# A change to a kernel

A Trainium2 kernel in Tile. Each change is traced through the code before it is run; then its result is given, and at the end why.

## The inputs

From the reference program:

~~~python
D_MODEL = 1024
BATCH = 1
SEQ = 1024
DEPTH = 2
GRID_W = 64
ROPE_BASE = 10000.0
EPS = 1e-6
Q_BLOCK = 128
N_GROUPS = 4
GROUP_W = D_MODEL // N_GROUPS
MIX_W = N_GROUPS * GROUP_W
A_HEADS = 4
A_NOPE = 64
A_ROPE = 32
A_VDIM = GROUP_W // A_HEADS
A_Q_LORA = 192
A_KV_LORA = 128
A_COLS = A_Q_LORA + A_KV_LORA + A_ROPE
B_HEADS = 4
B_KV_HEADS = 2
B_HDIM = GROUP_W // B_HEADS
B_COLS = (B_HEADS + 2 * B_KV_HEADS) * B_HDIM
C_HEADS = 4
C_HDIM = GROUP_W // C_HEADS
C_NGROUPS = 2
C_STATE = 64
C_CHUNK = 128
C_XBC = GROUP_W + 2 * C_NGROUPS * C_STATE
C_COLS = GROUP_W + C_XBC + 2 * C_HEADS
D_HEADS = 4
D_HDIM = GROUP_W // D_HEADS
D_CHUNK = 64
D_QKV = 3 * GROUP_W
D_COLS = D_QKV + GROUP_W + 4 * D_HEADS
IN_COLS = A_COLS + B_COLS + C_COLS + D_COLS
CONV_W = 3
D_FF = 2816
FFN_CONV_W = 3
kernel_name = "bidir_hybrid_parallel_heads_mla_gqa_ssd_deltanet"
_drawn_inputs = setup_inputs
def setup_inputs(seed: int = 0) -> dict:
    key = jax.random.key(seed)
    ks = iter(jax.random.split(key, 40))
    nrm = lambda shape, scale: jax.random.normal(next(ks), shape, jnp.float32) * scale
    gain = lambda shape: 1.0 + nrm(shape, 0.05)
    log_a = lambda h: jnp.log(jax.random.uniform(next(ks), (DEPTH, 2, h), jnp.float32, 1.0, 16.0))
    def dt_bias(h):
        dt = jnp.exp(jax.random.uniform(next(ks), (DEPTH, 2, h), jnp.float32, math.log(1e-3), math.log(1e-1)))
        return dt + jnp.log(-jnp.expm1(-dt))
    return {
        "x": nrm((BATCH, SEQ, D_MODEL), 1.0),
        "pre_mix_norm": gain((DEPTH, D_MODEL)),
        "w_in": nrm((DEPTH, D_MODEL, IN_COLS), D_MODEL ** -0.5),
        "a_q_norm": gain((DEPTH, A_Q_LORA)),
        "a_w_uq": nrm((DEPTH, A_Q_LORA, A_HEADS * (A_NOPE + A_ROPE)), A_Q_LORA ** -0.5),
        "a_kv_norm": gain((DEPTH, A_KV_LORA)),
        "a_w_ukv": nrm((DEPTH, A_KV_LORA, A_HEADS * (A_NOPE + A_VDIM)), A_KV_LORA ** -0.5),
        "a_out_norm": gain((DEPTH, GROUP_W)),
        "b_q_norm": gain((DEPTH, B_HDIM)),
        "b_k_norm": gain((DEPTH, B_HDIM)),
        "b_out_norm": gain((DEPTH, GROUP_W)),
        "c_conv_w": nrm((DEPTH, CONV_W, C_XBC), CONV_W ** -0.5),
        "c_conv_b": nrm((DEPTH, C_XBC), 0.02),
        "c_a_log": log_a(C_HEADS),
        "c_dt_bias": dt_bias(C_HEADS),
        "c_d_skip": 1.0 + nrm((DEPTH, C_HEADS), 0.1),
        "c_out_norm": gain((DEPTH, GROUP_W)),
        "d_conv_w": nrm((DEPTH, CONV_W, D_QKV), CONV_W ** -0.5),
        "d_a_log": log_a(D_HEADS),
        "d_dt_bias": dt_bias(D_HEADS),
        "d_out_norm": gain((DEPTH, D_HDIM)),
        "w_out": nrm((DEPTH, MIX_W, D_MODEL), MIX_W ** -0.5),
        "post_mix_norm": gain((DEPTH, D_MODEL)),
        "pre_ffn_norm": gain((DEPTH, D_MODEL)),
        "f_w_in": nrm((DEPTH, D_MODEL, 2 * D_FF), D_MODEL ** -0.5),
        "f_conv_w": nrm((DEPTH, FFN_CONV_W, 2 * D_FF), FFN_CONV_W ** -0.5),
        "f_conv_b": nrm((DEPTH, 2 * D_FF), 0.02),
        "f_w_out": nrm((DEPTH, D_FF, D_MODEL), D_FF ** -0.5),
        "post_ffn_norm": gain((DEPTH, D_MODEL)),
    }
def setup_inputs(seed=0):
    import zlib
    import numpy as np
    out = dict(_drawn_inputs(seed))
    spreads = {}
    factors = {}
    for name, (base, spread) in spreads.items():
        noise = np.random.default_rng([zlib.crc32(name.encode()), seed]).standard_normal(out[name].shape)
        drawn = base * np.exp(spread * noise) if base else spread * noise
        out[name] = __import__('jax').numpy.asarray(drawn.astype(out[name].dtype))
    for name, factor in factors.items():
        out[name] = (out[name] * factor).astype(out[name].dtype)
    return out
~~~

## The kernel

This version passes the check below. Parts that the changes do not touch are left out, as marked.

~~~python
import math
from contextlib import ExitStack, contextmanager
import numpy as np
import concourse.bass as bass
import concourse.tile as tile
from concourse import mybir
from concourse.masks import make_identity
F32 = mybir.dt.float32
F32R = mybir.dt.float32r
I32 = mybir.dt.int32
BF16 = mybir.dt.bfloat16
AF = mybir.ActivationFunctionType
ALU = mybir.AluOpType
AX = mybir.AxisListType
PSUM = bass.MemoryType.PSUM
DRAM = bass.MemoryType.DRAM
EPS = 1e-6
IN_A, IN_B, IN_ZC, IN_XBC, IN_DT, IN_QKV, IN_ZD, IN_AB = 0, 352, 864, 1120, 1632, 1640, 2408, 2664
N_MASK = 8 * 128 + 2 * 64 + 2 * 64 + 64
N_ROPE = 8 * (32 + 32 + 64 + 64)
DM = 1024
L = 1024
NT = 8
NK = 8
D_FF = 2816
NFF = D_FF // 128
class Trunk:
    def __init__(self, tc, ctx):
        self.tc = tc
        self.nc = tc.nc
        self.ctx = ctx
        self.uid = 0
    def nm(self, s):
        self.uid += 1
        return f"{s}_{self.uid}"
    def pool(self, stack, name, bufs=1, **kw):
        return stack.enter_context(self.tc.tile_pool(name=name, bufs=bufs, reuse_waits="tile", **kw)
                                   if "space" not in kw else
                                   self.tc.tile_pool(name=name, bufs=bufs, **kw))
    def t(self, pool, shape, dt, tag, **kw):
        return pool.tile(shape, dt, tag=tag, name=self.nm(tag), **kw)
    def setup(self, n4=33, n2=12, n1=24):
        nc = self.nc
        self.n4, self.n2, self.n1 = n4, n2, n1
        self.cst = self.pool(self.ctx, "cst")
        self.mem = self.pool(self.ctx, "mem")
        self.sml = self.pool(self.ctx, "sml", bufs=4)
        self.dr = self.pool(self.ctx, "dr", bufs=2, space=DRAM)
        self.ident = self.t(self.cst, [128, 128], F32, "ident")
        make_identity(nc, self.ident)
    def load_consts(self, masks, rope):
        nc = self.nc
        m = self.t(self.cst, [128, N_MASK], F32, "masks")
        nc.sync.dma_start(m, masks)
        self.mask = [m[:, i * 128:(i + 1) * 128] for i in range(8)]
        o = 8 * 128
        self.lmask = m[:, o:o + 128].rearrange("p (d i) -> p d i", d=2)
        self.half = [m[:, o + 128:o + 192], m[:, o + 192:o + 256]]
        self.ones = m[:, o + 256:o + 320]
        self.rope_src = rope
    def load_rope_a(self):
        a = self.s2([128, 512], nm="ropeA")
        self.nc.gpsimd.dma_start(a, self.rope_src[:, 0:512])
        self.cosA = a[:, 0:256].rearrange("p (t c) -> p t c", t=8)
        self.sinA = a[:, 256:512].rearrange("p (t c) -> p t c", t=8)
    def load_rope_b(self):
        b = self.s4([128, 1024], nm="ropeB")
        self.nc.gpsimd.dma_start(b, self.rope_src[:, 512:1536])
        self.cosB = b[:, 0:512].rearrange("p (t c) -> p t c", t=8)
        self.sinB = b[:, 512:1024].rearrange("p (t c) -> p t c", t=8)
    def s4(self, shape, dt=F32, nm="s4"):
        return self.mem.tile(shape, dt, tag="s4", name=self.nm(nm), bufs=self.n4)
    def s2(self, shape, dt=F32, nm="s2"):
        return self.mem.tile(shape, dt, tag="s2", name=self.nm(nm), bufs=self.n2)
    def s1(self, shape, dt=F32, nm="s1"):
        return self.mem.tile(shape, dt, tag="s1", name=self.nm(nm), bufs=self.n1)
    @contextmanager
    def psum(self, **bufs):
        with self.tc.tile_pool(name=self.nm("ps"), bufs=1, space=PSUM, reuse_waits="tile") as pool:
            old = getattr(self, "ps", None), getattr(self, "psb", None)
            self.ps, self.psb = pool, bufs
            yield
            self.ps, self.psb = old
    def pst(self, tag, shape):
        return self.ps.tile(shape, F32, tag=tag, name=self.nm(tag), bufs=self.psb[tag])
    def p2(self, shape):
        return self.pst("p2", shape)
    def p1(self, shape):
        return self.pst("p1", shape)
    def pt(self, shape):
        return self.pst("pt", shape)
    def sc(self, shape):
        return self.pst("sc", shape)
    def split(self, hi, lo, src, eng=None):
        nc = self.nc
        nc.scalar.activation(out=hi, in_=src, func=AF.Copy)
        (eng or nc.vector).tensor_tensor(lo, src, hi.bitcast(F32), op=ALU.subtract)
    def rstd(self, ss, inv_n, eps, n=1):
        nc = self.nc
        m = 1 if n == 1 else 8 if n <= 8 else 48
        a, y, u = (self.t(self.sml, [128, m], F32, f"rs{m}", bufs=(16 if m == 1 else 8 if m == 8 else 4))[:, :n] for _ in range(3))
        nc.vector.tensor_scalar(a, ss, inv_n, eps, op0=ALU.mult, op1=ALU.add)
        nc.vector.tensor_scalar(y.bitcast(I32), a.bitcast(I32), 1, None, op0=ALU.logical_shift_right)
        nc.vector.tensor_scalar(y.bitcast(I32), y.bitcast(I32), -1, 0x5F3759DF, op0=ALU.mult, op1=ALU.add)
        for _ in range(3):
            if n == 1:
                nc.vector.scalar_tensor_tensor(u, y, a, y, op0=ALU.mult, op1=ALU.mult)
            else:
                nc.vector.tensor_tensor(u, y, y, op=ALU.mult)
                nc.vector.tensor_tensor(u, u, a, op=ALU.mult)
            nc.vector.tensor_scalar(u, u, -0.5, 1.5, op0=ALU.mult, op1=ALU.add)
            nc.vector.tensor_tensor(y, y, u, op=ALU.mult)
        return y
    def bcast_row(self, vec):
        g = self.s4([128, vec.shape[-1]], nm="gain")
        self.nc.sync.dma_start(g, vec.unsqueeze(0).to_broadcast([128, vec.shape[-1]]))
        return g
    def sumsq(self, src):
        ss = self.t(self.sml, [128, 1], F32, "ss")
        junk = self.mem.tile([128, DM], BF16, tag="s2", name=self.nm("junk"), bufs=self.n2)
        self.nc.scalar.activation(out=junk[:, :src.shape[-1]], in_=src, func=AF.Square, accum_out=ss)
        return ss
    def h_mov(self, p, k, h):
        return self.hT[p][h][k // 2][:, k % 2, :]
    def h_sta(self, p, k, i):
        return self.hT[p][i // 4][k // 2][:, k % 2, (i % 4) * 128:(i % 4 + 1) * 128]
    def prenorm(self, xt, gain):
        r = self.rstd(self.sumsq(xt), 1.0 / DM, EPS)
        hn = self.s4([128, DM], nm="hn")
        self.nc.vector.scalar_tensor_tensor(hn, xt, r, gain, op0=ALU.mult, op1=ALU.mult)
        return hn
# ... lines 132 to 146 left out
    def postnorm(self, i, y, x_in, gain, x_out, fresh=False):
        nc = self.nc
        r = self.rstd(self.sumsq(y), 1.0 / DM, EPS)
        xr = self.s4([128, DM], nm="xr")
        nc.sync.dma_start(xr, x_in[i])
        yn = self.s4([128, DM], nm="yn") if fresh else y
        nc.vector.scalar_tensor_tensor(yn, y, r, gain, op0=ALU.mult, op1=ALU.mult)
        nc.gpsimd.tensor_tensor(xr, xr, yn, op=ALU.add)
        nc.sync.dma_start(x_out[i], xr)
        return xr
    def skew(self, n, *stages):
        state = {}
        for step in range(n + len(stages) - 1):
            for k, fn in enumerate(stages):
                i = step - k
                if 0 <= i < n:
                    state[i] = fn(i, state.get(i))
            yield
    def drain(self, gen):
        for _ in gen:
            pass
    def load_T(self, w, c0, eng=None):
        tiles = []
        for kh in range(2):
            raw = self.t(self.mem, [128, 4, 128], F32, "raw", bufs=5)
            self.nc.sync.dma_start(raw, w[kh * 512:(kh + 1) * 512, c0:c0 + 128].rearrange("(k p) c -> p k c", p=128))
            wh = self.mem.tile([128, 4, 128], F32R, tag="s2", name=self.nm("wh"), bufs=self.n2)
            wl = self.mem.tile([128, 4, 128], F32R, tag="s2", name=self.nm("wl"), bufs=self.n2)
            self.split(wh, wl, raw, eng)
            tiles.append((wh, wl))
        return tiles
    def gemm_T(self, tiles, halves_apart=False):
        nc = self.nc
        pm = self.p2([128, L])
        for hs in (((0,), (1,)) if halves_apart else ((0, 1),)):
            for k in range(NK):
                wh, wl = tiles[k // 4]
                for s, p, a, b in ((wh, 0, k == 0, False), (wh, 1, False, False), (wl, 0, False, k == 7)):
                    for h in hs:
                        nc.tensor.matmul(pm[:, h * 512:(h + 1) * 512], s[:, k % 4, :], self.h_mov(p, k, h), start=a, stop=b)
        return pm
# ... lines 188 to 200 left out
    def ffn_first(self, l, P):
        self.ffn_w = self.load_T(P["f_w_in"][l], 0)
    def ffn(self, l, P, tail):
        nc = self.nc
        w_in, w_out = P["f_w_in"][l], P["f_w_out"][l]
        G = 2
        NG = NFF // G
        acc = [None] * NT
        cw = self.t(self.cst, [128, 4, 2 * NFF], F32, "cw", bufs=1)
# ... lines 210 to 214 left out
        def side(pm, fi):
            y = self.s4([128, L], nm="cy")
            self.conv(y, pm, *(cw[:, j, fi:fi + 1] for j in range(4)))
            return y
        def post_gate(f, pm):
            y = side(pm, f)
            for h in range(2):
                hs = slice(h * 512, (h + 1) * 512)
                th = self.s2([128, 512], nm="th")
                nc.scalar.activation(out=th, in_=y[:, hs], func=AF.Tanh)
                nc.vector.scalar_tensor_tensor(y[:, hs], th, 1.0, y[:, hs], op0=ALU.add, op1=ALU.mult)
            gate[f] = y
        def post_up(f, pm):
            y = side(pm, NFF + f)
            g = gate.pop(f)
            nc.vector.tensor_tensor(y, y, g, op=ALU.mult)
            gh, gl = [], []
            for c in range(4):
                a, b = self.s1([128, 256], F32R, "gh"), self.s1([128, 256], F32R, "gl")
                self.split(a, b, y[:, c * 256:(c + 1) * 256])
                gh.append(a)
                gl.append(b)
            gT[f] = gh, gl
        def load_out(f):
            wh = self.s4([128, DM], F32R, "owh")
            wl = self.s4([128, DM], F32R, "owl")
            for c in range(2):
                cs = slice(c * 512, (c + 1) * 512)
                raw = self.t(self.mem, [128, 512], F32, "raw", bufs=5)
                nc.sync.dma_start(raw, w_out[f * 128:(f + 1) * 128, cs])
                self.split(wh[:, cs], wl[:, cs], raw)
            wT[f] = wh, wl
# ... lines 247 to 277 left out
    def conv(self, y, p, w0, w1, w2, b=None):
        nc = self.nc
        n = p.shape[-1]
        if b is None:
            nc.scalar.activation(out=y, in_=p, func=AF.Copy, scale=w1)
        else:
            nc.scalar.activation(out=y, in_=p, func=AF.Identity, scale=w1, bias=b)
        nc.vector.scalar_tensor_tensor(y[:, 1:], p[:, :n - 1], w0, y[:, 1:], op0=ALU.mult, op1=ALU.add)
        nc.vector.scalar_tensor_tensor(y[:, :n - 1], p[:, 1:], w2, y[:, :n - 1], op0=ALU.mult, op1=ALU.add)
def shape_consts():
# ... lines 288 to 290 left out
    same = (t // 64) == (i // 64)
# ... lines 292 to 297 left out
    for rot in (32, 64):
        row = np.repeat(np.arange(16), 64).astype(np.float32)
        col = np.tile(np.arange(64), 16).astype(np.float32)
# ... lines 301 to 305 left out
        sgn = np.tile(np.repeat(np.array([-1.0, 1.0], np.float32), rot // 4), 2)
# ... lines 307 to 309 left out
def bc(ap, axis, n):
    ap = ap.unsqueeze(axis)
    shape = list(ap.shape)
    shape[axis] = n
    return ap.to_broadcast(shape)
class Mix(Trunk):
    def par(self, shape, tag):
        return self.mem.tile(shape, F32, tag="par_" + tag, name=self.nm(tag), bufs=1)
# ... lines 318 to 347 left out
    def silu_inplace(self, y, th):
        nc = self.nc
        nc.scalar.activation(out=th, in_=y, func=AF.Tanh)
        nc.vector.scalar_tensor_tensor(y, th, 1.0, y, op0=ALU.add, op1=ALU.mult)
    def transposed(self, src, sink, n=128):
        for c in range(2):
            pt = self.pt([128, 4, 128])
            for t in range(4):
                self.nc.tensor.transpose(pt[:n, t, :], src(4 * c + t), self.ident)
            sink(c, pt[:n])
# ... lines 358 to 372 left out
    def nat_step(self, wt, i, evac):
        n = wt[0][0].shape[-1]
        po = self.p1([128, 512])[:, :n]
        for k in range(NK):
            for a, b in ((0, 0), (0, 1), (1, 0)):
                self.nc.tensor.matmul(po, self.h_sta(a, k, i), wt[k][b], start=(k == 0 and a == 0 and b == 0), stop=(k == 7 and a == 1))
        evac(i, po)
    def begin(self, l, P):
        w = P["w_in"][l]
        dram = lambda n, s: self.dr.tile(s, F32, name=self.nm(n), tag=n)
        self.pa_d, self.pb_d, self.z_d = dram("pa_d", [L, 352]), dram("pb_d", [L, 512]), dram("z_d", [L, 512])
        self.k_d, self.v_d, self.qT_d = dram("k_d", [L, 256]), dram("v_d", [L, 256]), dram("qT_d", [2, 128, L])
        self.xs_d, self.bn_d, self.bt_d = dram("xs_d", [L, 256]), dram("bn_d", [L, 128]), dram("bt_d", [128, L])
        self.ct_d = dram("ct_d", [8, 128, 2, 128])
        self.params(l, P)
        self.gin = self.par([128, 8, 24], "gin")
        self.wA = self.nat_load(w, [(IN_A, 352), (IN_DT, 8), (IN_AB, 16)])
        self.kT, self.qT = [None, None], [None, None]
    def step_a(self, i):
        nc = self.nc
        def evac(i, po):
            e = self.s2([128, 512], nm="pa")
            nc.scalar.activation(out=e[:, :376], in_=po, func=AF.Copy)
            nc.gpsimd.tensor_copy(self.gin[:, i, :], e[:, 352:376])
            nc.sync.dma_start(self.pa_d[i * 128:(i + 1) * 128, :], e[:, :352])
        self.nat_step(self.wA, i, evac)
# ... lines 399 to 401 left out
        def ev_b(i, po, o):
            e = self.s1([128, 256], nm="pb")
            nc.scalar.activation(out=e, in_=po, func=AF.Copy)
            nc.sync.dma_start(self.pb_d[i * 128:(i + 1) * 128, o:o + 256], e)
        def ev_z(i, po, o):
            th = self.s1([128, 256], nm="zth")
            nc.scalar.activation(out=th, in_=po, func=AF.Tanh, scale=0.5)
            nc.vector.scalar_tensor_tensor(th, th, 1.0, po, op0=ALU.add, op1=ALU.mult)
            nc.sync.dma_start(self.z_d[i * 128:(i + 1) * 128, o:o + 256], th)
# ... lines 411 to 420 left out
    def T_jobs(self, l, P):
        w = P["w_in"][l]
        jobs = []
        for typ, hp in ((1, 0), (0, 0), (1, 1), (0, 1), (2, 0), (2, 1)):
            jobs.append((w, IN_QKV + (typ * 2 + hp) * 128, lambda pm, typ=typ, hp=hp: self.d_tile(typ, hp, pm)))
        for j in (2, 3, 0, 1):
            jobs.append((w, IN_XBC + j * 128, lambda pm, j=j: self.c_tile(j, pm)))
        return jobs
# ... lines 429 to 442 left out
        def norm(c, p):
            sq = th[:, c * 512:(c + 1) * 512]
            p2 = p.rearrange("p t (h c) -> p (t h) c", h=2)
            nc.scalar.activation(out=sq.rearrange("p (a c) -> p a c", c=64), in_=p2, func=AF.Square)
            ss = self.t(self.sml, [128, 8], F32, "ss8")
            nc.vector.tensor_reduce(out=ss, in_=sq.rearrange("p (a c) -> p a c", c=64), axis=AX.X, op=ALU.add)
            r = self.rstd(ss, 1.0, 1e-6, 8)
            if typ == 0:
                nc.vector.tensor_scalar(r, r, 0.125, None, op0=ALU.mult)
            nc.vector.tensor_tensor(nt[:, 4 * c:4 * c + 4, :].rearrange("p t (h c) -> p (t h) c", h=2), p2, bc(r, 2, 64), op=ALU.mult)
# ... lines 453 to 544 left out
    def mixer_c(self, o_d):
# ... lines 546 to 549 left out
        S = lambda c, d: Sin[c // 4][:, c % 4, d]
        v.memset(S(0, 0), 0.0)
        v.memset(S(7, 1), 0.0)
        def load(c):
            xs = self.s1([128, 4, 64], nm="xs")
            nc.sync.dma_start(xs.rearrange("p h c -> p (h c)"), self.xs_d[c * 128:(c + 1) * 128, :])
            return xs
        def xc(xs, c, d):
            X = self.s1([128, 4, 64], nm="X")
            g.tensor_tensor(X, xs, bc(self.dt[:, c, 4 * d:4 * d + 4], 2, 64), op=ALU.mult)
            return X
        def loads(step):
            out = []
            for c in (step, 7 - step):
                bn = self.s1([128, 2, 64], nm="bn")
                nc.sync.dma_start(bn.rearrange("p g c -> p (g c)"), self.bn_d[c * 128:(c + 1) * 128, :])
                out.append((load(c), bn))
            return out
        nxt = loads(0)
        for step in range(7):
# ... lines 570 to 572 left out
            for d, c, to in ((0, step, step + 1), (1, 7 - step, 6 - step)):
                xs, bn = cur[d]
                X = xc(xs, c, d)
# ... lines 576 to 583 left out
        def load_out(c):
            bt, cz, z = self.s1([128, 128], nm="bt"), self.s1([128, 2, 128], nm="cz"), self.s1([128, 4, 64], nm="zc")
            nc.sync.dma_start(bt, self.bt_d[:, c * 128:(c + 1) * 128])
            nc.sync.dma_start(cz, self.ct_d[c])
            nc.sync.dma_start(z.rearrange("p a b -> p (a b)"), self.z_d[c * 128:(c + 1) * 128, 0:256])
            return load(c), bt, cz, z
        nxt = load_out(0)
        for c in range(8):
# ... lines 592 to 602 left out
            for d in range(2):
                Xs.append(xc(xs, c, d))
                R = self.s2([128, 4, 128], nm="R")
# ... lines 606 to 608 left out
                E = self.s2([128, 2, 2, 128], nm="E")
# ... lines 610 to 633 left out
    def d_prep(self):
        nc = self.nc
        v, g = nc.vector, nc.gpsimd
        self.ni_d = self.dr.tile([2, 8, 4, 2, 64, 64], F32, name=self.nm("ni_d"), tag="ni_d")
        self.u_d = self.dr.tile([2, 8, 4, 2, 2, 32, 32], F32, name=self.nm("u_d"), tag="u_d")
        self.x_d = self.dr.tile([2, 8, 4, 2, 32, 32], F32, name=self.nm("x_d"), tag="x_d")
        self.q_d = self.dr.tile([2, 8, 128, 256], F32, name=self.nm("q_d"), tag="q_d")
        self.kdc = self.par([128, 2, 8, 4], "kdc")
        v.tensor_tensor(self.kdc, self.ex[:, 6:8], self.bt.rearrange("p t (d h) -> p d t h", d=2), op=ALU.mult)
        for t in range(8):
            pd = self.p1([128, 2, 4, 64])
            R = self.s2([128, 2, 4, 64], nm="R")
# ... lines 646 to 648 left out
            E = self.s2([128, 2, 4, 64], nm="E")
# ... lines 650 to 671 left out
    def d_inverse(self):
# ... lines 673 to 703 left out
        NX, X = self.s4([128, 8, 4, 32], nm="NX"), self.s4([128, 8, 4, 32], nm="Xi")
# ... lines 705 to 722 left out
    def d_full_inverse(self, t, d):
        nc = self.nc
        U = self.s1([128, 4, 64], nm="U")
# ... lines 726 to 741 left out
    def mixer_d(self, o_d):
# ... lines 743 to 745 left out
        def chunk_ops(t, d):
            U = self.d_full_inverse(t, d)
# ... lines 748 to 778 left out
        S = None
# ... lines 780 to 783 left out
        for s in range(16):
# ... lines 785 to 816 left out
            if s < 15:
                S = S2
# ... lines 819 to 827 left out
        yield
    def scan_out(self, Qt, Od, o_d, s, S, vt, dc, qs):
        nc = self.nc
        v, g = nc.vector, nc.gpsimd
# ... lines 832 to 848 left out
        for d, t, cc in dc:
            rows = slice(64 * cc, 64 * cc + 64)
            dst = Od[t // 4][rows, t % 4]
            src = po[cc][rows, 128:384].rearrange("p (a c) -> p a c", a=4)
            if S is None:
                nc.scalar.activation(out=dst, in_=src, func=AF.Copy)
            elif s < 8:
                v.tensor_tensor(dst, tq[rows], src, op=ALU.add)
            else:
                v.tensor_tensor(tq[rows], tq[rows], src, op=ALU.add)
                g.tensor_tensor(dst, dst, tq[rows], op=ALU.add)
        if s >= 8 and s % 2 == 1:
            for t in (s // 2, (15 - s) // 2):
                self.d_out(t, Od[t // 4][:, t % 4], o_d)
    def d_out(self, t, o, o_d):
        nc = self.nc
        v, g = nc.vector, nc.gpsimd
        sq = self.s1([128, 4, 64])
        nc.scalar.activation(out=sq, in_=o, func=AF.Square)
        ss = self.t(self.sml, [128, 4], F32, "ss4")
        v.tensor_reduce(out=ss, in_=sq, axis=AX.X, op=ALU.add)
        r = self.rstd(ss, 1.0 / 64, EPS, 4)
        z = self.s1([128, 4, 64])
        ck = slice(t * 128, (t + 1) * 128)
        nc.sync.dma_start(z.rearrange("p a b -> p (a b)"), self.z_d[ck, 256:512])
        g.tensor_tensor(z, z, self.og[:, 3, :].rearrange("p (a b) -> p a b", a=4), op=ALU.mult)
# ... lines 875 to 877 left out
    def attend(self, scale, nh, get_q, get_k, get_v, o_nat, passes, done=None):
        nc = self.nc
        v = nc.vector
        state = {}
        def scores(h, t):
            if t == 0:
                state["K"] = get_k(h)
            if t % 4 == 0:
                state["Q"] = get_q(h, t // 4)
            K, Q = state["K"], state["Q"]
            qs = slice((t % 4) * 128, (t % 4) * 128 + 128)
            s = self.p2([128, L])
            for c in range(2):
                for pi, (qi, ki) in enumerate(passes):
                    nc.tensor.matmul(s[:, c * 512:(c + 1) * 512], Q[qi][:, qs], K[ki][:, c * 512:(c + 1) * 512], start=(pi == 0), stop=(pi == len(passes) - 1))
            nm = self.t(self.sml, [128, 1], F32, "nm")
            v.reduce_max(nm, s, axis=AX.X)
            v.tensor_scalar(nm, nm, -scale, None, op0=ALU.mult)
            return h, t, s, nm
        def weights(h, t, s, nm):
            p = self.s4([128, L], nm="p")
            rs = self.t(self.sml, [128, 1], F32, "rs")
            nc.scalar.activation(out=p, in_=s, func=AF.Exp, scale=scale, bias=nm, accum_out=rs)
            v.reciprocal(rs, rs)
            return h, t, p, rs
        def flip(h, t, p, rs):
            pT = self.s4([128, 8, 128], nm="pT")
            self.transposed(lambda k: p[:, k * 128:(k + 1) * 128],
                            lambda c, pt: nc.scalar.activation(out=pT[:, 4 * c:4 * c + 4, :], in_=pt, func=AF.Copy))
            return h, t, pT, rs
        def gather(h, t, pT, rs):
            V = get_v(h)
            pv = self.pt([128, 64])
            for kt in range(8):
                nc.tensor.matmul(pv, pT[:, kt, :], V(kt), start=(kt == 0), stop=(kt == 7))
            nc.scalar.activation(out=o_nat[t // 4][:, t % 4, h * 64:h * 64 + 64], in_=pv, func=AF.Copy, scale=rs)
            if done and h == nh - 1:
                done(t)
        a = b = s = None
        for i in range(nh * 8 + 2):
            if i < nh * 8:
                s = scores(*divmod(i, 8))
            f = flip(*a) if a else None
            a = weights(*s) if s else None
            if b:
                gather(*b)
            b, s = f, None
            yield
    def group_out(self, o_nat, gi, o_d):
        nc = self.nc
        ss = self.t(self.sml, [128, 8], F32, "ss8")
        for t in range(8):
            junk = self.s1([128, 256])
            nc.scalar.activation(out=junk, in_=o_nat[t // 4][:, t % 4, :], func=AF.Square, accum_out=ss[:, t:t + 1])
        r = self.rstd(ss, 1.0 / 256, EPS, 8)
        for t in range(8):
            o = o_nat[t // 4][:, t % 4, :]
            nc.vector.scalar_tensor_tensor(o, o, r[:, t:t + 1], self.og[:, gi, :], op0=ALU.mult, op1=ALU.mult)
            nc.sync.dma_start(o_d[t * 128:(t + 1) * 128, gi * 256:gi * 256 + 256], o)
    def rope(self, eng, out, x, cos, sin, tmp, tmp2):
        r = x.shape[-1] // 4
        eng.tensor_tensor(tmp, x, cos, op=ALU.mult)
        for s in range(2):
            for hf in range(2):
                a, b = (2 * s + hf) * r, (2 * s + 1 - hf) * r
                eng.tensor_tensor(tmp2[..., a:a + r], x[..., b:b + r], sin[..., a:a + r], op=ALU.mult)
        for o in out:
            eng.tensor_tensor(o, tmp, tmp2, op=ALU.add)
    def prep_b(self, l, P):
        nc = self.nc
        v, g = nc.vector, nc.gpsimd
        self.load_rope_b()
        tab = []
        for n in ("b_q_norm", "b_k_norm"):
            gr = self.t(self.mem, [128, 2, 64], F32, "gB", bufs=2)
            nc.gpsimd.dma_start(gr[:, 0, :], P[n][l].unsqueeze(0).to_broadcast([128, 64]))
            for s in range(2):
                for hf in range(2):
                    a, b = (2 * s + hf) * 16, (2 * s + 1 - hf) * 16
                    g.tensor_copy(gr[:, 1, a:a + 16], gr[:, 0, b:b + 16])
            tb = self.s4([128, 2, 8, 64], nm="tabB")
            g.tensor_tensor(tb[:, 0], self.cosB, bc(gr[:, 0, :], 1, 8), op=ALU.mult)
            g.tensor_tensor(tb[:, 1], self.sinB, bc(gr[:, 1, :], 1, 8), op=ALU.mult)
            tab.append(tb)
        V = self.s4([128, 8, 2, 64], nm="Vb")
        kd = []
        qb_d = self.dr.tile([L, 256], F32, name=self.nm("qb_d"), tag="qb_d")
        for p in range(4):
            pb = self.s4([128, 2, 512], nm="pB")
            nc.sync.dma_start(pb, self.pb_d[p * 256:(p + 1) * 256, :].rearrange("(t p) c -> p t c", p=128))
            sq = self.s4([128, 2, 6, 64])
            nc.scalar.activation(out=sq.rearrange("p t h c -> p t (h c)"), in_=pb[:, :, :384], func=AF.Square)
            ss = self.t(self.sml, [128, 12], F32, "ss12", bufs=2)
            v.tensor_reduce(out=ss, in_=sq.rearrange("p t h c -> p (t h) c"), axis=AX.X, op=ALU.add)
            r = self.rstd(ss, 1.0 / 64, EPS, 12)
            for t2 in range(2):
                x3 = pb[:, t2, :384].rearrange("p (h c) -> p h c", h=6)
                v.tensor_tensor(x3, x3, bc(r[:, t2 * 6:t2 * 6 + 6], 2, 64), op=ALU.mult)
            kt = self.s2([128, 2, 2, 2, 64], nm="kdup")
            for tb, h0, hn in ((tab[1], 4, 2), (tab[0], 0, 4)):
                for t2 in range(2):
                    x = pb[:, t2, h0 * 64:(h0 + hn) * 64].rearrange("p (h c) -> p h c", h=hn)
                    t = 2 * p + t2
                    tmp, tmp2 = self.s1([128, hn, 64]), self.s1([128, hn, 64])
                    outs = [kt[:, t2, :, 0, :], kt[:, t2, :, 1, :]] if h0 else [x]
                    self.rope(v, outs, x, bc(tb[:, 0, t, :], 1, hn), bc(tb[:, 1, t, :], 1, hn), tmp, tmp2)
            nc.sync.dma_start(qb_d[p * 256:(p + 1) * 256, :].rearrange("(t p) c -> p t c", p=128), pb[:, :, 0:256])
            kd.append(kt)
            yield
            g.tensor_copy(V[:, 2 * p:2 * p + 2], pb[:, :, 384:512].rearrange("p t (j c) -> p t j c", j=2))
        kh = []
        for j in range(2):
            k = self.s4([128, 8, 128], F32R, "khl")
            def sink(c, pt):
                ks = k[:, 4 * c:4 * c + 4, :]
                nc.scalar.activation(out=ks, in_=pt, func=AF.Copy)
                v.tensor_tensor(ks[64:128], pt[64:128], ks[64:128].bitcast(F32), op=ALU.subtract)
            self.transposed(lambda t: kd[t // 2][:, t % 2, j, :, :].rearrange("p a c -> p (a c)"), sink)
            kh.append(k.rearrange("p t c -> p (t c)"))
            yield
        self.b_state = kh, V, qb_d
    def attend_b(self, tail):
        nc = self.nc
        kh, V, qb_d = self.b_state
        def get_q(h, half):
            qn = self.s2([128, 4, 2, 64], nm="qn")
            for a in range(2):
                nc.sync.dma_start(qn[:, :, a, :], qb_d[half * 512:(half + 1) * 512, h * 64:h * 64 + 64].rearrange("(t p) c -> p t c", p=128))
            pq = self.pt([128, 4, 128])
            for i in range(4):
                nc.tensor.transpose(pq[:, i, :], qn[:, i, :, :].rearrange("p a c -> p (a c)"), self.ident)
            qh, ql = self.s2([128, 512], F32R, "qh"), self.s2([128, 512], F32R, "ql")
            self.split(qh, ql, pq.rearrange("p a c -> p (a c)"))
            return qh, ql
        o_nat = [self.s4([128, 4, 256], nm="oB") for _ in range(2)]
        self.oB = {}
        def done(t):
            o = o_nat[t // 4][:, t % 4, :]
            r = self.rstd(self.sumsq(o), 1.0 / 256, EPS)
            self.oB[t] = self.s1([128, 256], nm="oBn")
            nc.vector.scalar_tensor_tensor(self.oB[t], o, r, self.og[:, 1, :], op0=ALU.mult, op1=ALU.mult)
            if t in (1, 3, 5):
                next(tail)
        yield from self.attend(0.125, 4, get_q, lambda h: (kh[h // 2],), lambda h: (lambda kt: V[:, kt, h // 2, :]), o_nat, ((0, 0), (1, 0)), done)
    def prep_a(self, l, P):
        nc = self.nc
        v, g = nc.vector, nc.gpsimd
        self.load_rope_a()
        wq = []
        for i, (r0, rn) in enumerate(((0, 128), (128, 64))):
            raw = self.t(self.mem, [128, 512], F32, "raw", bufs=5)
            nc.sync.dma_start(raw[:rn, :384], P["a_w_uq"][l, r0:r0 + rn, :])
            ww = self.s4([128, 2, 512], F32R, "wuq")
            nc.scalar.activation(out=ww[:rn, 0, :384], in_=raw[:rn, :384], func=AF.Copy, scale=self.gcol[:rn, i:i + 1])
            v.scalar_tensor_tensor(ww[:rn, 1, :384], raw[:rn, :384], self.gcol[:rn, i:i + 1], ww[:rn, 0, :384].bitcast(F32), op0=ALU.mult, op1=ALU.subtract)
            wq.append(ww[:rn])
        raw = self.t(self.mem, [128, 512], F32, "raw", bufs=5)
        nc.sync.dma_start(raw, P["a_w_ukv"][l])
        wkv = self.s4([128, 2, 512], F32R, "wukv")
        nc.scalar.activation(out=wkv[:, 0, :], in_=raw, func=AF.Copy, scale=self.gcol[:, 2:3])
        v.scalar_tensor_tensor(wkv[:, 1, :], raw, self.gcol[:, 2:3], wkv[:, 0, :].bitcast(F32), op0=ALU.mult, op1=ALU.subtract)
        ssq, ssk = self.t(self.sml, [128, 8], F32, "ss8"), self.t(self.sml, [128, 8], F32, "ss8")
        for t in range(8):
            junk = self.s1([128, 256])
# ... lines 1042 to 1045 left out
            nc.scalar.activation(out=junk[:, :128], in_=src[:, 192:320], func=AF.Square, accum_out=ssk[:, t:t + 1])
        rq = self.rstd(ssq, 1.0 / 192, EPS, 8)
        rk = self.rstd(ssk, 1.0 / 128, EPS, 8)
        VA = []
        qa_d = self.dr.tile([L, 4, 96], F32, name=self.nm("qa_d"), tag="qa_d")
        ka_d = self.dr.tile([L, 4, 96], F32, name=self.nm("ka_d"), tag="ka_d")
        for t in range(8):
            src = self.s2([128, 352], nm="pa2")
            nc.sync.dma_start(src, self.pa_d[t * 128:(t + 1) * 128, :])
            if t % 4 == 0:
                VA.append(self.s4([128, 4, 4, 64], nm="VA"))
            pl = self.pt([128, 3, 128])
            nc.tensor.transpose(pl[:, 0, :], src[:, 0:128], self.ident)
            nc.tensor.transpose(pl[:, 1, :], src[:, 192:320], self.ident)
            nc.tensor.transpose(pl[:64, 2, :], src[:, 128:192], self.ident)
            lh, ll = self.s2([128, 3, 128], F32R, "lh"), self.s2([128, 3, 128], F32R, "ll")
            self.split(lh[:, 0:2, :], ll[:, 0:2, :], pl[:, 0:2, :])
            self.split(lh[:64, 2, :], ll[:64, 2, :], pl[:64, 2, :])
            pq = self.pt([128, 384])
            for i, (a, b) in enumerate(((0, 0), (0, 1), (1, 0))):
                st = (lh, ll)[a]
                nc.tensor.matmul(pq, st[:, 0, :], wq[0][:, b, :384], start=(i == 0), stop=False)
                nc.tensor.matmul(pq, st[:64, 2, :], wq[1][:, b, :384], start=False, stop=(i == 2))
            pk = self.pt([128, 4, 128])
            for i, (a, b) in enumerate(((0, 0), (0, 1), (1, 0))):
                nc.tensor.matmul(pk, (lh, ll)[a][:, 1, :], wkv[:, b, :], start=(i == 0), stop=(i == 2))
            q = self.s2([128, 4, 96], nm="qa")
            nc.scalar.activation(out=q.rearrange("p h c -> p (h c)"), in_=pq, func=AF.Copy, scale=rq[:, t:t + 1])
            k = self.s2([128, 4, 96], nm="ka")
            nc.scalar.activation(out=k[:, :, 0:64], in_=pk[:, :, 0:64], func=AF.Copy, scale=rk[:, t:t + 1])
            nc.scalar.activation(out=VA[-1][:, t % 4], in_=pk[:, :, 64:128], func=AF.Copy, scale=rk[:, t:t + 1])
            tmp, tmp2 = self.s1([128, 4, 32]), self.s1([128, 4, 32])
            cos, sin = self.cosA[:, t, :], self.sinA[:, t, :]
            self.rope(v, [q[:, :, 64:96]], q[:, :, 64:96], bc(cos, 1, 4), bc(sin, 1, 4), tmp, tmp2)
            tmp = self.s1([128, 32])
            tmp2 = self.s1([128, 32])
            self.rope(g, [tmp], src[:, 320:352], cos, sin, tmp, tmp2)
            g.tensor_copy(k[:, :, 64:96], bc(tmp, 1, 4))
            nc.sync.dma_start(qa_d[t * 128:(t + 1) * 128], q)
            nc.sync.dma_start(ka_d[t * 128:(t + 1) * 128], k)
            yield
        self.a_state = VA, qa_d, ka_d
    def attend_a(self, o_d):
        nc = self.nc
        VA, qa_d, ka_d = self.a_state
        def get_q(h, half):
            qn = self.s2([128, 4, 96], nm="qn")
            nc.sync.dma_start(qn, qa_d[half * 512:(half + 1) * 512, h, :].rearrange("(t p) c -> p t c", p=128))
            pq = self.pt([128, 4, 128])
            for i in range(4):
                nc.tensor.transpose(pq[:96, i, :], qn[:, i, :], self.ident)
            qh, ql = self.s2([128, 512], F32R, "qh"), self.s2([128, 512], F32R, "ql")
            self.split(qh[:96], ql[:96], pq[:96].rearrange("p a c -> p (a c)"))
            return qh[:96], ql[:96]
        def get_k(h):
            kn = self.s4([128, 8, 96], nm="kn")
            nc.sync.dma_start(kn, ka_d[:, h, :].rearrange("(t p) c -> p t c", p=128))
            kh, kl = self.s4([128, 8, 128], F32R, "kh"), self.s4([128, 8, 128], F32R, "kl")
            self.transposed(lambda t: kn[:, t, :], lambda c, pt: self.split(kh[:96, 4 * c:4 * c + 4, :], kl[:96, 4 * c:4 * c + 4, :], pt),
                            n=96)
            return kh[:96].rearrange("p t c -> p (t c)"), kl[:96].rearrange("p t c -> p (t c)")
        o_nat = [self.s4([128, 4, 256], nm="oA") for _ in range(2)]
        yield from self.attend(96 ** -0.5, 4, get_q, get_k, lambda h: (lambda kt: VA[kt // 4][:, kt % 4, h, :]), o_nat, ((0, 0), (0, 1), (1, 0)))
        self.group_out(o_nat, 0, o_d)
    def weave(self, *streams):
        items = []
        for i, (gen, n, t0, t1) in enumerate(streams):
            items.append([t0, i, gen, (t1 - t0) / n, True])
        while items:
            it = min(items, key=lambda x: (x[0], x[1]))
            try:
                next(it[2])
                it[0] += it[3]
            except StopIteration:
                items.remove(it)
    def chain(self, *gens):
        for g in gens:
            yield from g
    def mix(self, l, P, o_d, tail):
        first = self.load_T(*self.T_jobs(l, P)[0][:2])
        self.gates()
        self.weave((self.run_T(self.T_jobs(l, P), first, self.nc.gpsimd), 11, 0, 11),
                   (self.nats(l, P), 33, 9.5, 19),
                   (self.d_prep(), 8, 4.5, 9.5),
                   (self.d_inverse(), 66, 9.6, 18),
                   (self.mixer_c(o_d), 15, 11, 19))
        att = self.chain(self.prep_a(l, P), self.attend_a(o_d), self.prep_b(l, P), self.attend_b(tail))
        self.weave((self.mixer_d(o_d), 35, 0, 60), (att, 8 + 34 + 6 + 34, 0, 84))
    def out_proj(self, l, P, o_d, *tail):
        nc = self.nc
        W = []
        for k in range(NK):
            ws = [self.s4([128, DM], F32R, "wo") for _ in range(2)]
            for c in range(2):
                cs = slice(c * 512, (c + 1) * 512)
                raw = self.t(self.mem, [128, 512], F32, "raw", bufs=5)
                nc.sync.dma_start(raw, P["w_out"][l, k * 128:(k + 1) * 128, cs])
                self.split(ws[0][:, cs], ws[1][:, cs], raw)
            W.append(ws)
        def load(i, _):
            op = {1: self.oB.pop(i)}
# ... lines 1147 to 1150 left out
            for c in range(2):
                pt = self.pt([128, 4, 128])
                for k in range(4):
                    nc.tensor.transpose(pt[:, k, :], op[c * 2 + k // 2][:, (k % 2) * 128:(k % 2) * 128 + 128], self.ident)
                for k in range(2):
                    a, b = self.s1([128, 2, 128], F32R, "oh"), self.s1([128, 2, 128], F32R, "ol")
                    self.split(a, b, pt[:, 2 * k:2 * k + 2, :])
                    oh.append(a)
                    ol.append(b)
            return oh, ol
        def product(i, st):
            oh, ol = st
            y = self.p2([128, DM])
            for c in range(2):
                cs = slice(c * 512, (c + 1) * 512)
                for k in range(NK):
                    for s, w in ((oh, 0), (oh, 1), (ol, 0)):
                        nc.tensor.matmul(y[:, cs], s[k // 2][:, k % 2, :], W[k][w][:, cs],
                                         start=(k == 0 and s is oh and w == 0), stop=(k == 7 and s is ol))
            return y
        yield from self.skew(NT, load, product, *tail)
    def run(self, P, out, layers=2):
# ... lines 1173 to 1176 left out
        def first(i, _):
            xt = self.s4([128, DM], nm="x")
            nc.sync.dma_start(xt, x_in[i])
            return self.prenorm(xt, gain)
        with self.psum(p2=2, pt=2, p1=2):
# ... lines 1182 to 1186 left out
    def layer(self, l, P, x_in, out, last):
        tiled = lambda ap: ap.rearrange("(i p) d -> i p d", p=128)
        o_d = self.dr.tile([L, DM], F32, name=self.nm("o_d"), tag="o_d")
        x_mid = tiled(self.dr.tile([L, DM], F32, name=self.nm("x_mid"), tag="x_mid"))
        self.x_out = x_out = tiled(out[0]) if last else tiled(self.dr.tile([L, DM], F32, name=self.nm("x_nxt"), tag="x_nxt"))
        gains, held = [], []
        def flip(i, hn):
            if i < 4:
                self.hT_tile(i, hn)
            else:
                held.append((i, hn))
        def start(i, y):
            if i == 0:
                gains.extend(self.bcast_row(P[n][l]) for n in ("post_mix_norm", "pre_ffn_norm"))
            return self.postnorm(i, y, x_in, gains[0], x_mid, True)
# ... lines 1202 to 1207 left out
        def end():
            gp = self.bcast_row(P["post_ffn_norm"][l])
            st = [lambda i, y: self.postnorm(i, y, x_mid, gp, x_out)]
            if not last:
                gn = self.bcast_row(P["pre_mix_norm"][l + 1])
                self.begin(l + 1, P)
                st += [lambda i, xr: self.prenorm(xr, gn), lambda i, hn: self.hT_tile(i, hn), lambda i, _: self.step_a(i)]
            return st
        self.ffn(l, P, end)
def trunk_kernel(tc, out, masks, rope, **params):
    with ExitStack() as ctx:
        m = Mix(tc, ctx)
        m.setup()
        m.load_consts(masks, rope)
        m.run(params, out)
_NAMES = ["x", "pre_mix_norm", "w_in", "a_q_norm", "a_w_uq", "a_kv_norm", "a_w_ukv", "a_out_norm",
# ... lines 1224 to 1226 left out
def kernel(**inputs):
# ... lines 1228 to 1232 left out
    for name in _NAMES + ["masks", "rope"]:
        a = np.ascontiguousarray({"masks": masks, "rope": rope}[name] if name in ("masks", "rope") else inputs[name])
        arrays[f"in_{name}_dram"] = a
        aps[name] = nc.dram_tensor(f"in_{name}_dram", a.shape, mybir.dt.from_np(a.dtype), kind="ExternalInput").ap()
    out = nc.dram_tensor("out_0_dram", (1, L, DM), F32, kind="ExternalOutput").ap()
# ... lines 1238 to 1242 left out
~~~

## The check

Each version is built for the chip and then run in the instruction-level simulator with its race detector on. The run must end, and the outputs must be finite and agree with the reference within bounds. A version can fail by a data race, a semaphore race, a deadlock, NaN or inf, wrong values, a read of memory that it has not written, or a refusal by the build. The simulator fills memory that was never written with NaN and refuses most reads of bytes that still belong to an earlier tile. Tile gives a tile its slot at its first write; tiles of one tag take their slots in the order in which the code first writes them, while other ready work may be reordered; a deadlock over slots is found when the kernel is built. The race detector takes semaphore waits and drains, with what follows from them, as order. Queue order serves between TensorE's matmuls and transposes, except in the row-tile case below; on another engine it does not order a compute instruction's write after an earlier compute instruction's read, whatever the distance. It also counts as data races, when nothing orders them, two engines on one PSUM bank and 32-partition quadrant, reads included; two matmuls from different row tiles of one tiling mode into one bank and quadrant; and two Pool instructions in which different Q7 cores both read or both write the same 16 partitions, the cores being counted from each operand's start partition. A wait on an engine's compute instruction covers its earlier compute instructions. Most reads of SBUF or PSUM bytes last written under another tensor's name are refused, padding included.

## Change 1, to the kernel above

~~~diff
--- before.py
+++ after.py
@@ -48,6 +48,9 @@
         self.dr = self.pool(self.ctx, "dr", bufs=2, space=DRAM)
         self.ident = self.t(self.cst, [128, 128], F32, "ident")
         make_identity(nc, self.ident)
+        self.fold = self.t(self.cst, [128, 64], F32, "fold")
+        for r in (slice(0, 64), slice(64, 128)):
+            nc.gpsimd.tensor_copy(self.fold[r], self.ident[r, r])
     def load_consts(self, masks, rope):
         nc = self.nc
         m = self.t(self.cst, [128, N_MASK], F32, "masks")
@@ -901,26 +904,43 @@
             v.reciprocal(rs, rs)
             return h, t, p, rs
         def flip(h, t, p, rs):
-            pT = self.s4([128, 8, 128], nm="pT")
+            q2 = t % 2
+            if q2 == 0:
+                state["P"] = [[self.s4([128, 4, 256], F32R, "pT") for _ in range(2)] for _ in range(2)]
+                state["rs"] = []
+            pT = state["P"]
+            state["rs"].append(rs)
+            qs = slice(q2 * 128, q2 * 128 + 128)
             self.transposed(lambda k: p[:, k * 128:(k + 1) * 128],
-                            lambda c, pt: nc.scalar.activation(out=pT[:, 4 * c:4 * c + 4, :], in_=pt, func=AF.Copy))
-            return h, t, pT, rs
-        def gather(h, t, pT, rs):
+                            lambda c, pt: self.split(pT[c][0][:, :, qs], pT[c][1][:, :, qs], pt))
+            return (h, t, pT, state["rs"]) if q2 else None
+        def product(h, t, pT, rs):
             V = get_v(h)
-            pv = self.pt([128, 64])
+            pv = self.pt([128, 256])
             for kt in range(8):
-                nc.tensor.matmul(pv, pT[:, kt, :], V(kt), start=(kt == 0), stop=(kt == 7))
-            nc.scalar.activation(out=o_nat[t // 4][:, t % 4, h * 64:h * 64 + 64], in_=pv, func=AF.Copy, scale=rs)
-            if done and h == nh - 1:
-                done(t)
-        a = b = s = None
-        for i in range(nh * 8 + 2):
+                for i in range(2):
+                    nc.tensor.matmul(pv, V(kt), pT[kt // 4][i][:, kt % 4, :], start=(kt == 0 and i == 0), stop=(kt == 7 and i == 1))
+            o = self.s1([128, 256], nm="pv")
+            nc.scalar.activation(out=o, in_=pv, func=AF.Copy)
+            return h, t, o, rs
+        def gather(h, t1, o, rs):
+            pn = self.pt([128, 2, 64])
+            for q2 in range(2):
+                nc.tensor.matmul(pn[:, q2, :], o[:, q2 * 128:q2 * 128 + 128], self.fold, start=True, stop=True)
+            for q2 in range(2):
+                t = t1 - 1 + q2
+                nc.scalar.activation(out=o_nat[t // 4][:, t % 4, h * 64:h * 64 + 64], in_=pn[:, q2, :], func=AF.Copy, scale=rs[q2])
+                if done and h == nh - 1:
+                    done(t)
+        a = b = c = s = None
+        for i in range(nh * 8 + 3):
             if i < nh * 8:
                 s = scores(*divmod(i, 8))
             f = flip(*a) if a else None
             a = weights(*s) if s else None
-            if b:
-                gather(*b)
+            if c:
+                gather(*c)
+            c = product(*b) if b else None
             b, s = f, None
             yield
     def group_out(self, o_nat, gi, o_d):
@@ -959,7 +979,7 @@
             g.tensor_tensor(tb[:, 0], self.cosB, bc(gr[:, 0, :], 1, 8), op=ALU.mult)
             g.tensor_tensor(tb[:, 1], self.sinB, bc(gr[:, 1, :], 1, 8), op=ALU.mult)
             tab.append(tb)
-        V = self.s4([128, 8, 2, 64], nm="Vb")
+        V = [self.s4([128, 8, 128], F32R, "Vb") for _ in range(2)]
         kd = []
         qb_d = self.dr.tile([L, 256], F32, name=self.nm("qb_d"), tag="qb_d")
         for p in range(4):
@@ -984,7 +1004,8 @@
             nc.sync.dma_start(qb_d[p * 256:(p + 1) * 256, :].rearrange("(t p) c -> p t c", p=128), pb[:, :, 0:256])
             kd.append(kt)
             yield
-            g.tensor_copy(V[:, 2 * p:2 * p + 2], pb[:, :, 384:512].rearrange("p t (j c) -> p t j c", j=2))
+            for j in range(2):
+                self.split(V[j][:, 2 * p:2 * p + 2, 0:64], V[j][:, 2 * p:2 * p + 2, 64:128], pb[:, :, 384 + 64 * j:448 + 64 * j], g)
         kh = []
         for j in range(2):
             k = self.s4([128, 8, 128], F32R, "khl")
@@ -1016,9 +1037,9 @@
             r = self.rstd(self.sumsq(o), 1.0 / 256, EPS)
             self.oB[t] = self.s1([128, 256], nm="oBn")
             nc.vector.scalar_tensor_tensor(self.oB[t], o, r, self.og[:, 1, :], op0=ALU.mult, op1=ALU.mult)
-            if t in (1, 3, 5):
+            if t == 5:
                 next(tail)
-        yield from self.attend(0.125, 4, get_q, lambda h: (kh[h // 2],), lambda h: (lambda kt: V[:, kt, h // 2, :]), o_nat, ((0, 0), (1, 0)), done)
+        yield from self.attend(0.125, 4, get_q, lambda h: (kh[h // 2],), lambda h: (lambda kt: V[h // 2][:, kt, :]), o_nat, ((0, 0), (1, 0)), done)
     def prep_a(self, l, P):
         nc = self.nc
         v, g = nc.vector, nc.gpsimd
@@ -1052,8 +1073,8 @@
         for t in range(8):
             src = self.s2([128, 352], nm="pa2")
             nc.sync.dma_start(src, self.pa_d[t * 128:(t + 1) * 128, :])
-            if t % 4 == 0:
-                VA.append(self.s4([128, 4, 4, 64], nm="VA"))
+            if t % 2 == 0:
+                VA.append(self.s4([128, 2, 4, 128], F32R, "VA"))
             pl = self.pt([128, 3, 128])
             nc.tensor.transpose(pl[:, 0, :], src[:, 0:128], self.ident)
             nc.tensor.transpose(pl[:, 1, :], src[:, 192:320], self.ident)
@@ -1073,7 +1094,9 @@
             nc.scalar.activation(out=q.rearrange("p h c -> p (h c)"), in_=pq, func=AF.Copy, scale=rq[:, t:t + 1])
             k = self.s2([128, 4, 96], nm="ka")
             nc.scalar.activation(out=k[:, :, 0:64], in_=pk[:, :, 0:64], func=AF.Copy, scale=rk[:, t:t + 1])
-            nc.scalar.activation(out=VA[-1][:, t % 4], in_=pk[:, :, 64:128], func=AF.Copy, scale=rk[:, t:t + 1])
+            V = VA[-1][:, t % 2]
+            nc.scalar.activation(out=V[:, :, 0:64], in_=pk[:, :, 64:128], func=AF.Copy, scale=rk[:, t:t + 1])
+            v.scalar_tensor_tensor(V[:, :, 64:128], pk[:, :, 64:128], rk[:, t:t + 1], V[:, :, 0:64].bitcast(F32), op0=ALU.mult, op1=ALU.subtract)
             tmp, tmp2 = self.s1([128, 4, 32]), self.s1([128, 4, 32])
             cos, sin = self.cosA[:, t, :], self.sinA[:, t, :]
             self.rope(v, [q[:, :, 64:96]], q[:, :, 64:96], bc(cos, 1, 4), bc(sin, 1, 4), tmp, tmp2)
@@ -1105,7 +1128,7 @@
                             n=96)
             return kh[:96].rearrange("p t c -> p (t c)"), kl[:96].rearrange("p t c -> p (t c)")
         o_nat = [self.s4([128, 4, 256], nm="oA") for _ in range(2)]
-        yield from self.attend(96 ** -0.5, 4, get_q, get_k, lambda h: (lambda kt: VA[kt // 4][:, kt % 4, h, :]), o_nat, ((0, 0), (0, 1), (1, 0)))
+        yield from self.attend(96 ** -0.5, 4, get_q, get_k, lambda h: (lambda kt: VA[kt // 2][:, kt % 2, h, :]), o_nat, ((0, 0), (0, 1), (1, 0)))
         self.group_out(o_nat, 0, o_d)
     def weave(self, *streams):
         items = []
~~~

### Trace

1. The diff, hunk by hunk.
 - `setup`: new `fold` [128, 64] F32 in `cst`, filled by two Pool copies from `ident`.
 - `flip`: four F32R `pT` tiles (tag s4, 4 KiB each) per two query blocks; `state["rs"]` collects the pair's `rs`.
 - `product`: `pv` becomes [128, 256] (tag pt), 16 F32R matmuls, evacuated into an s1 tile.
 - `gather`: `pn` [128, 2, 64] (tag pt), two matmuls against `fold`, two scaled copies. The loop gets one more trip and a variable `c`.
 - `prep_b`: `V` becomes two F32R s4 tiles with high and low halves; Pool does the subtraction.
 - `done`: `next(tail)` only at t == 5.
 - `prep_a`: `VA` becomes four s4 tiles with high and low halves; `get_v` is reindexed to match.

2. `fold`. For r = 0:64, `self.ident[r, r]` is the upper left 64x64 block; for 64:128 it is the lower right block. So fold[p, j] is 1 where p mod 64 == j. All 128 rows are written under that name before any read. Are the Pool cores a problem? The second copy starts at partition 64, so its first core serves 64 to 79, where `make_identity` used another core. The Trainium skill's GPSIMD page says consecutive Pool instructions do not order the cores. The copy reads what `make_identity` wrote, a read after write inside the tracked tile `ident`, for which Tile generates the wait. The two copies touch disjoint partitions of both tiles. Closed by that dependency. Growth is 256 bytes; the full total cannot be formed, because `params` is left out.

3. Trips of the loop, i = 0, 1, 2, 3, 4.
 - i=0: scores 0, weights 0.
 - i=1: flip 0 (q2 = 0, makes the tiles, returns None), weights 1.
 - i=2: flip 1 returns the tuple, weights 2, b is set.
 - i=3: flip 2 makes new tiles in `state["P"]`, weights 3, then product of pair 0/1 from its own tuple.
 - i=4: flip 3, weights 4, gather pair 0/1.
 The middle is the same with period 2. At the end, block 31 is flipped at i=32, multiplied at 33 and gathered at 34. `range(nh * 8 + 3)` is 35 trips, last index 34. The rebinding of `state["rs"]` leaves the old list inside the tuple. Nothing is lost.

4. Slots of `rs`. Pool `sml` has bufs=4 and tag "rs" gives no other count; `rstd` uses rs1, rs8 and rs48, which are other tags. At i=4 blocks 0 to 3 are unread, and weights 4 stands before gather 0/1 in the code. Is this a cycle? The Exp of block 4 has `accum_out=rs`, a fifth tile, so it needs the release of rs 0, which follows gather's first scaled copy. That copy needs `pn`, hence the s1 tile from product at i=3 and a pt slot after flip 3. Flip 3 reads p of block 3, already written. None of these needs block 4's Exp, its p or its rs. Since other ready work may be reordered and same-tag first writes keep code order, gather goes ahead and Exp 4 follows. At h = 3, `done` after the copies uses s2, s1, ss and rs1, apart from the `next(tail)` of step 6, and nothing there feeds back into the copy. The cost is a delay, not a cycle.

5. Slots of s4 (33). Peak in `attend` at an even flip: old pT 4 plus new pT 4, one p. In A add VA 4, o_nat 2, kh and kl 2: 17. In B add V 2, kh 2, o_nat 2: 15. `get_k` at t = 0 comes with 4 pT only, because the pair 4/5 was multiplied one trip earlier, and the old K has had its last read. That leaves 15 slots beside A and `self.og` for `mixer_d`, whose allocations are partly left out; no printed line exceeds that.

6. The tail. `done(5)` for h = 3 happens in the gather at i=32. By then all scores are issued, so kh is dead; V 1, o_nat 1, pT 4 of the pair 6/7 and `self.og` remain. `out_proj` writes 16 "wo" tiles: 23 of 33. The gains and `postnorm` tiles belong to later steps of `skew`, now after attention. Does `load(0)` find its input? `self.oB[0]` was set at t=0. `mixer_d` has 35 steps to time 60, and this point lies beyond 80, so its o_d writes precede it in program order. `load`'s middle lines are left out.

7. Slots of s1 (24). After attention, oB 1 to 7 are live (7) and load(0) holds 8 tiles. Load(1) needs 8 more, and oB[1] is released after its c=0 transposes: 8 + 6 + 8 = 22. If three `op` tiles were s1 as well, they would be gone by the last pair, with 20 at the midpoint. Then product(0) frees 8. The attention's own "pv" tile is read before `done` is called. It fits.

8. PSUM. `pv` is 256 fp32, 1 KiB, one bank; start only at kt=0, i=0, stop at kt=7, i=1. `pn`'s two matmuls both use start=True in one bank. The Trainium skill's PSUM page says `first_mm` clears bits over the bank, not data; each group is a single matmul, so no partial sum is lost. Both matmuls precede the ScalarE reads, and the dependency tracking orders them. The pt tile order is flip's two, `pn`, `pv`, each with its readers right behind it, so no circle.

9. Values. `pv` rows 0 to 63 hold Vhi.T P and rows 64 to 127 Vlo.T P, each over P high and low. The `fold` matmul gives out[q, c] = o[c, q] + o[64 + c, q], the full sum. Scaling by `rs[q2]`, on partition q, matches t = t1 - 1 + q2. All F32R operands are written as F32R: pT by `split`, V by ScalarE and Pool, VA by ScalarE and Vector. `fold` and `o` are both F32.

10. Coverage. VA: t 0 to 7 fill `VA[t//2][:, t%2]`, both halves, and the reader uses `kt // 2`, `kt % 2`. V: p 0 to 3 fill `2p:2p+2`, both halves, j 0 and 1, and `h // 2` picks the KV head. `pb[:, :, 384 + 64 * j:448 + 64 * j]` is [128, 2, 64], the shape of the targets. The new Vector instruction in `prep_a` has one PSUM tensor, a pointer scalar and one SBUF tensor, which is legal. Pool sees only SBUF.

11. Weighing. No fault is met on the printed lines. The riskiest new access is the fifth "rs" tile; it closes because `gather(*c)` depends on nothing from that trip's `weights`. What remains is unseen s4 use in `mixer_d` and the space total. The forecast is a pass.

Verdict before the run: it passes the check (chance of passing: 80 in 100).

### Result

The version deadlocked.

~~~text
DeadlockException: Deadlock detected!
Tile cw_5708_27810 (needed by I-27811, InstDMACopy from kernel.py::214) is waiting for a slot of tag 'cw' of pool 'cst' (bufs=1); all of that tag's slots are held by cw_2417_11362.
Tile gB_4862_24199 (needed by I-24200, InstDMACopy from kernel.py::973) is waiting for a slot of tag 'gB' of pool 'mem' (bufs=2); all of that tag's slots are held by gB_1571_7751, gB_1573_7760.
Tile raw_2125_10068 (needed by I-10069, InstDMACopy from kernel.py::1165) is waiting for a slot of tag 'raw' of pool 'mem' (bufs=5); all of that tag's slots are held by raw_2116_10044, raw_2117_10048, raw_2120_10054, raw_2121_10058, raw_2124_10064.
Tile p2_1064_5467 (needed by I-5468, InstMatmult from kernel.py::895) is waiting for a slot of tag 'p2' of pool 'ps_5' (bufs=2); all of that tag's slots are held by p2_1038_5353, p2_1045_5386.
Tile rs_1043_5378 (needed by I-5379, InstActivation from kernel.py::903) is waiting for a slot of tag 'rs' of pool 'sml' (bufs=4); all of that tag's slots are held by rs_1015_5244, rs_969_5059, rs_992_5154, rs_998_5182.
Tile p1_1084_5552 (needed by I-5554, InstMatmult from kernel.py::842) is waiting for a slot of tag 'p1' of pool 'ps_5' (bufs=2); all of that tag's slots are held by p1_1061_5452, p1_1062_5458.
If the tiles on a line above must be live at the same time, raise bufs= for their tag or give some of them another tag.
  line 1261, in kernel: with tile.TileContext(nc) as tc:
~~~

## Trying a fix

The 'rs' line has four tiles held and a fifth, rs_1043_5378, wanted by the Exp at line 903. Two query blocks now share one `gather`. At i=4 blocks 0 to 3 hold the four slots, and `weights` of block 4 stands before the first `gather` in code. That `gather` would free rs, but its scaled copy is also the first write of `o_nat[0]`, tag s4. The same Exp first writes block 4's `p`, also s4, earlier in code, and first writes of one tag keep code order. So the copy waits for the Exp and the Exp for the copy. The change's pairing and later `gather` set this off. One repair is to put the release before the fifth claim. Placing `gather` before `weights` costs no space and also covers `o_nat[1]` at i=8.

~~~diff
--- before.py
+++ after.py
@@ -938,7 +938,7 @@
                 s = scores(*divmod(i, 8))
             f = flip(*a) if a else None
-            a = weights(*s) if s else None
             if c:
                 gather(*c)
+            a = weights(*s) if s else None
             c = product(*b) if b else None
             b, s = f, None
~~~

With `gather(*c)` first, `o_nat` is first written before block 4's `p`, and two rs slots come free before the fifth is claimed; four slots then suffice throughout. The copy needs only `pn`, the earlier product and old rs tiles, so no new circle appears. No space is added. The remaining risk is what the deadlock hid: s4 demand beside `mixer_d`, whose lines are partly left out, and the single `next(tail)`. A pass is likelier than not. Chance of passing: 77 in 100.

The patched version passed the check.

The pass confirms that the circle is gone and that space and the single `next(tail)` hold; the patched version was not run on a chip. It cures the fault. In even trips from i=4 to i=30 the Exp still waits for an `rs` slot, since the tag has only four. By the same reasoning a fifth slot for `rs` should also mend it, but that was not run. "The copy needs only `pn`, the earlier product and old rs tiles": the first copy into each `o_nat` tile also needs an s4 slot.

## Why change 1 failed

The checker's rule, stated with the check, decides it: a tile gets its slot at its first write, and tiles of one tag are first written in code order. The message prints only the `rs` side of the circle; the s4 side follows from this rule and the code, and the pass of the reordered code agrees with it. In the original, `gather` reached block 0 at i=2 with three of the four `rs` tiles live. The Exp before it in the code could therefore always get its slot, and the first write of `o_nat` could follow.

On a chip. The build stops while the instructions are being ordered, so no program exists and nothing reaches a chip.

The trace in hindsight. Step 4 went wrong. It found the fifth tile, then closed it with "None of these needs block 4's Exp, its p or its rs" and "gather goes ahead". It checked `pn`, the s1 tile and the pt slot, but never the destination of the scaled copy. It even quoted the first-write rule without applying it to `o_nat`, whose tiles come from `self.s4` just as `p` does.

Step 5 treated s4 only as a count of 33 and never looked at the order of that tag's first writes; the patched version passed with the same 33 slots. Step 8's pt order, "flip's two, `pn`, `pv`", is also wrong, though harmless: `gather` and `product` fall on alternate trips (4 and 5), each after that trip's two tiles of `flip` where the trip has a `flip`, and `get_q` and `get_k` add pt tiles on some trips. Step 11 repeated step 4's error.

To carry over. When a change delays the consumer that frees a slot past one more producer of that tag, check every destination of the consumer: if it is a tile's first write, it also waits for all earlier first writes of that destination's tag, which may include the blocked producer's own output.
